# A change to a kernel

A Trainium2 kernel in raw Bass for eight cores. Each change is traced through the code before it is run; then its result is given, and at the end why.

## The inputs

From the reference program:

~~~python
D_MODEL = 2048
BATCH = 4
SEQ = 2048
DEPTH = 1
DEC_BATCH = 32
DEC_SEQ = 16
PAST_LEN = 4096
CHUNK = 64
Q_BLOCK = 128
EPS = 1e-6
MLA_HEADS = 8
Q_LORA = 512
KV_LORA = 512
NOPE_DIM = 128
ROPE_DIM = 64
V_DIM = 128
ROPE_THETA = 10000.0
MLA_SCALE = (NOPE_DIM + ROPE_DIM) ** -0.5
GLA_HEADS = 4
GLA_DK = 128
GLA_DV = 256
GATE_RANK = 16
GATE_TAU = 16.0
MLA_WIDTH = MLA_HEADS * V_DIM
GLA_WIDTH = GLA_HEADS * GLA_DV
MIX_WIDTH = MLA_WIDTH + GLA_WIDTH
IN_SPLITS = (Q_LORA, KV_LORA, ROPE_DIM, GLA_HEADS * GLA_DK, GLA_HEADS * GLA_DK, GLA_WIDTH, GATE_RANK, GLA_WIDTH)
D_IN = Q_LORA + KV_LORA + ROPE_DIM + 2 * GLA_HEADS * GLA_DK + GLA_WIDTH + GATE_RANK + GLA_WIDTH
D_FF = -(-8 * D_MODEL // (3 * 256)) * 256
PLE_DIM = 256
def setup_inputs(seed: int = 0) -> dict:
    key = jax.random.key(seed)
    ks = jax.random.split(key, 32)
    def nrm(k, shape, scale):
        return jax.random.normal(k, shape, jnp.float32) * scale
    def gain(k, n):
        return 1.0 + 0.05 * jax.random.normal(k, (DEPTH, n), jnp.float32)
    return {
        "x_prompt": nrm(ks[0], (BATCH, SEQ, D_MODEL), 1.0),
        "x_sample": nrm(ks[1], (DEC_BATCH, DEC_SEQ, D_MODEL), 1.0),
        "cache_ckv": nrm(ks[2], (DEPTH, DEC_BATCH, PAST_LEN, KV_LORA), 1.0),
        "cache_krope": nrm(ks[3], (DEPTH, DEC_BATCH, PAST_LEN, ROPE_DIM), 1.0),
        "state_gla": nrm(ks[4], (DEPTH, DEC_BATCH, GLA_HEADS, GLA_DK, GLA_DV), 2.0),
        "p_prompt": nrm(ks[5], (DEPTH, BATCH, SEQ, PLE_DIM), 1.0),
        "p_sample": nrm(ks[6], (DEPTH, DEC_BATCH, DEC_SEQ, PLE_DIM), 1.0),
        "g_pre_mix": gain(ks[7], D_MODEL),
        "w_in": nrm(ks[8], (DEPTH, D_MODEL, D_IN), D_MODEL ** -0.5),
        "g_q": gain(ks[9], Q_LORA),
        "w_uq": nrm(ks[10], (DEPTH, Q_LORA, MLA_HEADS * (NOPE_DIM + ROPE_DIM)), Q_LORA ** -0.5),
        "w_uk": nrm(ks[11], (DEPTH, KV_LORA, MLA_HEADS, NOPE_DIM), KV_LORA ** -0.5),
        "g_kv": gain(ks[12], KV_LORA),
        "w_ga": nrm(ks[13], (DEPTH, GATE_RANK, GLA_HEADS * GLA_DK), GATE_RANK ** -0.5),
        "b_ga": nrm(ks[14], (DEPTH, GLA_HEADS * GLA_DK), 0.1),
        "w_uv": nrm(ks[15], (DEPTH, KV_LORA, MLA_HEADS, V_DIM), KV_LORA ** -0.5),
        "g_gla": gain(ks[16], GLA_DV),
        "w_out": nrm(ks[17], (DEPTH, MIX_WIDTH, D_MODEL), MIX_WIDTH ** -0.5),
        "g_post_mix": gain(ks[18], D_MODEL),
        "g_pre_ffn": gain(ks[19], D_MODEL),
        "w_gate": nrm(ks[20], (DEPTH, D_MODEL, D_FF), D_MODEL ** -0.5),
        "w_up": nrm(ks[21], (DEPTH, D_MODEL, D_FF), D_MODEL ** -0.5),
        "w_down": nrm(ks[22], (DEPTH, D_FF, D_MODEL), D_FF ** -0.5),
        "g_post_ffn": gain(ks[23], D_MODEL),
        "w_ple": nrm(ks[24], (DEPTH, PLE_DIM, D_MODEL), PLE_DIM ** -0.5),
        "w_ple_gate": nrm(ks[25], (DEPTH, D_MODEL, D_MODEL), D_MODEL ** -0.5),
    }
~~~

## The kernel

This version passes the check below. Parts that the changes do not touch are left out, as marked.

~~~python
import numpy as np
import concourse.bass as bass
import concourse.mybir as mybir
from concourse.bass_utils import run_bass_kernel_spmd
from contextlib import ExitStack
F32 = mybir.dt.float32
BF16 = mybir.dt.bfloat16
AF = mybir.ActivationFunctionType
ALU = mybir.AluOpType
D = 2048
NOWN = 1088
NNAT = 2112
# ... lines 13 to 18 left out
class Arena:
    def __init__(self, nc, st, nbytes):
        self.nbytes = nbytes
        self.t = st.enter_context(nc.sbuf_tensor("arena", [128, nbytes // 4], F32))
        self.top = 0
    def at(self, off, shape, dt):
        es = 2 if dt == BF16 else 4
        n = int(np.prod(shape))
        nb = (n * es + LINE - 1) // LINE * LINE
        assert off % LINE == 0 and off + nb <= self.nbytes, (off, nb)
        ap = self.t[:, off // 4:(off + nb) // 4]
        if dt == BF16:
            ap = ap.bitcast(BF16)
        ap = ap[:, 0:n]
        if len(shape) == 2:
            ap = ap.rearrange("p (a b) -> p a b", b=shape[1])
        elif len(shape) == 3:
            ap = ap.rearrange("p (a b c) -> p a b c", b=shape[1], c=shape[2])
        self.end = off + nb
        return ap
# ... lines 39 to 42 left out
    def ring(self, n, shape, dt):
        return [self.alloc(shape, dt) for _ in range(n)]
class ConstPack:
# ... lines 46 to 49 left out
    def add(self, name, arr):
# ... lines 51 to 63 left out
def build_consts(p):
# ... lines 65 to 70 left out
    cb.add("ident", np.eye(128))
    cb.add("shift64", np.eye(64, 128, k=64))
    cb.add("Mrev", (u > t) / 16)
    cb.add("Mmid", ((u >= 64) & (u <= t)) / 16 - ((u < 64) & (u > t)) / 16)
    cb.add("Mincl_s", (same & (us <= ts)) / 16)
    cb.add("Mrev_s", (same & (us > ts)) / 16)
    cb.add("ind3", np.concatenate([u >= 0, u < 64, u >= 64], axis=1) / 16)
    cb.add("ind_s", (us // 16 == np.arange(4)[None, :]) / 16)
    cb.add("mask_p", u <= t)
    cb.add("mask_s", same & (us <= ts))
    cb.add("matt", u // 64 <= t // 64)
    cb.add("ones0", np.full((128, 128), float(p)))
    cf.add("rowm_s", us // 16 == np.arange(4)[None, :])
# ... lines 84 to 93 left out
def build_program(cf_off, cf_n, cb_off, cb_n):
# ... lines 95 to 101 left out
    x_ownT = din("x_ownT", [D, NOWN])
# ... lines 103 to 133 left out
    with ExitStack() as st:
        sem = lambda name: st.enter_context(nc.semaphore(name))
        sems = lambda name, n: [sem(f"{name}{i}") for i in range(n)]
        A = Arena(nc, st, 207 * 1024)
# ... lines 138 to 144 left out
        D_X = A.top
        D_RING = D_X + 95744
# ... lines 147 to 158 left out
        def cfv(name, rows=128, c0=0, c1=None):
            o, n = cf_off[name]
            return CF[0:rows, o + c0:o + (n if c1 is None else c1)]
        def cbv(name, rows=128, c0=0, c1=None):
            o, n = cb_off[name]
            return CB[0:rows, o + c0:o + (n if c1 is None else c1)]
# ... lines 165 to 170 left out
        WV = A.ring(2, (16, 512), BF16)
# ... lines 172 to 179 left out
        a_self, d_self = sem("act_step"), sem("dve_step")
        n_self = {"act": 0, "dve": 0}
        stage_end = {e: sem(f"stage_end_{e}") for e in ("act", "dve")}
        s_const, s_cb, s_init = sem("const_loaded"), sem("const_bf16"), sem("zeroed")
# ... lines 184 to 210 left out
        s_x, s_wkg, s_wl = sems("x_loaded", 8), sem("kg_w_loaded"), sems("w_loaded", 16)
        s_wc, s_wk, s_wv, s_wq = s_wl[0:4], s_wl[4], s_wl[5:7], s_wl[7]
        s_sq, s_xss, s_rb, s_xg = sem("x_squared"), sem("x_sum_done"), sem("x_rstd_ready"), sem("x_gained")
        s_cm, s_sqc, s_csum, s_ct1, s_fn = (sem("ckv_done"), sem("ckv_squared"), sem("ckv_sum_done"), sem("ckv_var_ready"),
                                           sem("ckv_rms"))
        s_cfd, s_cb2, s_kg, s_kgb, s_kgt, s_kgT = (sem("ckv_normed"), sem("ckvT_ready"), sem("kg_done"), sem("kg_bf16"),
                                                   sem("kg_transposed"), sem("kgT_ready"))
        s_cst, s_kst, s_rope = sems("ckv_stored", 2), sems("kr_stored", 2), sem("rope_table_loaded")
# ... lines 219 to 367 left out
        def pa_dve(e):
            def gains(G, lo, hi):
                for s in range(GRP[G][0] + lo, GRP[G][0] + hi):
# ... lines 371 to 381 left out
            for G, (s0, ns, T) in enumerate(GRP):
# ... lines 383 to 392 left out
                e.scalar_tensor_tensor(out=fnc[:, 0:w], in0=PS[4][:, 0:w], scalar=EPS * 512 / D, in1=fnc[:, 0:w], op0=ALU.mult,
                                       op1=ALU.add).then_inc(s_ct1, 1)
# ... lines 395 to 424 left out
                k = dve_step(e.tensor_tensor(out=krf[0:T, 0:ns, :], in0=rtc[0:T, 0:ns, :], in1=rts[0:T, 0:ns, :], op=ALU.add))
# ... lines 426 to 443 left out
        at = A.at(mix_at + 15360, (4, 128), BF16)
# ... lines 445 to 467 left out
        s_gate, s_ln, s_la, s_cs, s_ec, s_E, s_eb = (sem("gate_done"), sem("gate_ln"), sem("la_ready"), sem("cumsum_done"),
                                                     sem("decay_cols_done"), sem("decay_ready"), sem("eb_ready"))
        s_p, s_kt, s_vb, s_qt = sem("proj_done"), sem("k_decayed"), sem("v_ready"), sem("q_decayed")
        s_tr, s_kq, s_A, s_at, s_sb = sem("qk_transposed"), sem("qkT_ready"), sem("attn_done"), sem("attn_masked"), sem("state_bf16")
        s_o, s_sqo, s_so, s_rso, s_mx = sem("o_done"), sem("o_squared"), sem("o_sum_done"), sem("o_rms"), sem("o_mixed")
        s_S, s_Ss, s_sm, s_gst = sem("state_added"), sem("state_scaled"), sems("smp_state_loaded", 4), sem("gla_stored")
        s_smb = sem("smp_state_bf16")
# ... lines 475 to 505 left out
        def g_pe(e):
# ... lines 507 to 593 left out
            def update(s, lo=0, hi=None):
# ... lines 595 to 597 left out
                for i_ in range(lo, n_up(s) if hi is None else hi):
# ... lines 599 to 754 left out
        def g_dve(e):
# ... lines 756 to 805 left out
            def state_add(s, lo=0, hi=None):
                e.wait_ge(s_eb, s + 1)
                for i_ in range(lo, n_up(s) if hi is None else hi):
# ... lines 809 to 819 left out
                    for h in (2 * (i_ % 2), 2 * (i_ % 2) + 1):
# ... lines 821 to 824 left out
                        i = e.scalar_tensor_tensor(out=S_f[:, h, :], in0=S_f[:, h, :], scalar=eb_r[s % 2][:, c:c + 1],
                                                   in1=pbank(key)[:, h % 2 * 256:(h % 2 + 1) * 256], op0=ALU.mult, op1=ALU.add)
# ... lines 827 to 886 left out
        s_wuq = sem("uq_w_loaded")
        w_loads_before = lambda place: 2 if place < 4 else 1
        s_bf, s_cqc, s_rsq = sem("own_free"), sem("cq_copied"), sem("rstd_own_ready")
        s_cqs, s_cqv, s_cqr, s_cqn = sem("cq_sum_done"), sem("cq_var_ready"), sem("cq_rms"), sem("cq_normed")
        s_silr = sem("r_silu")
        s_tr2, s_rg, s_px, s_qr = sem("r_scaled"), sem("r_gated"), sem("q_rope_done"), sem("q_rope_ready")
# ... lines 893 to 915 left out
        def own_latents(e, lo, hi):
            for v in range(lo, hi):
# ... lines 918 to 933 left out
        def own_squares(e, lo, hi):
            for v in range(lo, hi):
# ... lines 936 to 950 left out
        def own_copies(e, lo, hi):
            for v in range(lo, hi):
# ... lines 953 to 958 left out
        def own_var(e, gi):
# ... lines 960 to 964 left out
            e.scalar_tensor_tensor(out=fq[:, 0:N], in0=vv[:, 0:N], scalar=512 * EPS, in1=PS[4][:, 0:N], op0=ALU.mult,
                                   op1=ALU.add).then_inc(s_cqv, 1)
# ... lines 967 to 1020 left out
        def q_dve(e):
# ... lines 1022 to 1043 left out
            for n in range(24):
# ... lines 1045 to 1054 left out
                e.tensor_tensor(out=q_ropeT[0:64, h, t0:t0 + N], in0=ta[0:64, 0:N], in1=tb[0:64, 0:N],
                                op=ALU.add).then_inc(s_qr, 1)
        A.top = XT0
        WUK = A.alloc((4, 1024), BF16)
        WUV = A.alloc((4, 1024), BF16)
        K_r = A.ring(2, (2048,), BF16)
        V_r = A.ring(2, (16, 128), BF16)
        ctok_r = A.ring(5, (4, 576), BF16)
        WUKT = A.at(A.top, (8, 512), BF16)
        cT_r = A.ring(2, (5, 512), BF16)
        assert A.top <= wv_at - 16384
        A.top = wv_at - 16384 + 34816
        P_r = A.ring(4, (512,), BF16)
# ... lines 1068 to 1071 left out
        Ps_r = A.ring(2, (512,), BF16)
        Pn = A.alloc((4, 64), BF16)
        pTs_r = A.ring(2, (512,), BF16)
# ... lines 1075 to 1096 left out
        for t, (a, s) in enumerate(SETS):
            if t + 2 < NS:
                ring_use.append(("sc", t + 2))
            if expand_after(a, s) is not None:
                ring_use.append(("ex", a // 2 + 1, expand_after(a, s)))
            x = step_after(a, s)
            if x is not None:
# ... lines 1104 to 1113 left out
        s_wuk, s_wuv, s_wukt = sem("wuk_loaded"), sem("wuv_loaded"), sem("wukT_loaded")
        s_qlat, s_qs, s_qm = sem("qlat_done"), sem("qlat_ready"), sem("q_new_ready")
        s_ex, s_exK, s_exV = sem("expanded"), sem("K_ready"), sem("V_ready")
        s_sc, s_exp, s_msk, s_pv, s_fin = sem("scores_done"), sem("exp_ready"), sem("masked"), sem("pv_done"), sem("mla_mixed")
        s_ct, s_T, s_tA, s_tD = sems("cache_loaded", 5), sem("transposed"), sem("trans_copied_act"), sem("trans_copied_dve")
        s_ssc, s_nb, s_sP, s_al = sem("smp_scores_done"), sem("smp_max_ready"), sem("smp_exp_ready"), sem("smp_alpha_ready")
        s_pvs, s_acc, s_son, s_uv, s_uvA = (sem("smp_pv_done"), sem("smp_acc_ready"), sem("smp_on_ready"), sem("smp_uv_done"),
                                           sem("smp_mixed"))
# ... lines 1122 to 1135 left out
        def c_pool(e):
# ... lines 1137 to 1141 left out
            for c in range(32):
                if c >= 5:
                    e.wait_ge(s_pvs, g_of(c - 5) + 1)
                src = c_all[c // 8].rearrange("(p r) n -> p r n", r=32)[:, c % 8 * 4:c % 8 * 4 + 4, :]
                e.dma_start(out=ctok_r[c % 5], in_=src).then_inc(s_ct[c % 5], 16)
        def c_pe(e):
# ... lines 1148 to 1162 left out
            def scores(t):
                a, s = SETS[t]
                v, h, lo = v_at[("sc", t)], a // 2, lo_of(a, s)
# ... lines 1166 to 1168 left out
                e.matmul(PS[v % 3][:, lo:512], lhsT=K_r[h % 2][:, ks], rhs=q_nopeT[:, h, q_cols(a, s)], start=True, stop=False,
                         skip_group_check=True)
                e.matmul(PS[v % 3][:, lo:512], lhsT=kgT[0:64, ks], rhs=q_ropeT[0:64, h, q_cols(a, s)], start=False,
                         stop=True, skip_group_check=True).then_inc(s_sc, 1)
            def pv(t):
                a, s = SETS[t]
                h, lo, last = a // 2, lo_of(a, s), s == 8 * (a % 2) + 7
# ... lines 1176 to 1183 left out
                p = P_r[t % 4][:, lo:512]
                e.matmul(PS[3][:, lo:512], lhsT=V_r[h % 2][:, s, :], rhs=p, start=s == 0, stop=last, skip_group_check=True)
                e.matmul(PS[4][:, lo:512], lhsT=cbv("ones0") if s == 0 else ones, rhs=p, start=s == 0, stop=last, skip_group_check=True).then_inc(s_pv, 1)
# ... lines 1187 to 1193 left out
            def sample_step(x):
# ... lines 1195 to 1203 left out
                if s_ is not None:
# ... lines 1205 to 1247 left out
                if s_ is not None:
# ... lines 1249 to 1278 left out
            for t, (a, s) in enumerate(SETS):
# ... lines 1280 to 1282 left out
                if expand_after(a, s) is not None:
                    expand(a // 2 + 1, expand_after(a, s))
                if step_after(a, s) is not None:
# ... lines 1286 to 1300 left out
        def c_act(e):
            def exp_set(t):
                a, s = SETS[t]
                lo, v = lo_of(a, s), v_at[("sc", t)]
# ... lines 1305 to 1307 left out
                e.activation(out=P_r[t % 4][:, lo:512], in_=PS[v % 3][:, lo:512], func=AF.Exp,
# ... lines 1309 to 1345 left out
            for t, (a, s) in enumerate(SETS):
# ... lines 1347 to 1349 left out
                if k is not None and k < 4:
                    k_copy(a // 2 + 1, k)
                if step_after(a, s) is not None:
# ... lines 1353 to 1355 left out
        def c_dve(e):
            def mask_set(t):
                a, s = SETS[t]
                if is_masked(a, s):
                    p = P_r[t % 4][:, lo_of(a, s):lo_of(a, s) + 128]
                    e.wait_ge(s_exp, t + 1)
                    e.tensor_tensor(out=p, in0=p, in1=cbv("matt"),
                                    op=ALU.mult).then_inc(s_msk, 1)
            def v_copy(h, k):
                e.wait_ge(s_ex, 8 * h + k + 1)
                e.tensor_copy(out=V_r[h % 2][:, (k - 4) * 4:(k - 3) * 4, :],
                              in_=PS[v_at[("ex", h, k)] % 3].rearrange("p (a b) -> p a b", b=128)).then_inc(s_exV, 1)
            def finish(a, t):
                e.wait_ge(s_pv, t + 1)
                k = dve_step(e.reciprocal(out=rl, in_=PS[4]))
                e.wait_ge(d_self, k)
                e.tensor_tensor(out=mixT[:, a // 2, a % 2 * 512:a % 2 * 512 + 512], in0=PS[3], in1=rl,
                                op=ALU.mult).then_inc(s_fin, 1)
            def sample_step(x):
                for u in trans_of_step(x):
                    if u % 2 == 1:
                        e.wait_ge(s_T, u + 1)
                        o, i = trans_out(u)
                        e.tensor_copy(out=o, in_=i).then_inc(s_tD, 1)
                g = x - 1
                if 0 <= g < NG:
                    w = 16 if g % 9 == 0 else 512
                    e.wait_ge(s_ssc, g + 1)
                    k = dve_step(e.reduce_max(out=mxc[:, g:g + 1], in_=PS[v_at[("S", g)] % 3][:, 0:w], axis=mybir.AxisListType.X))
                    e.wait_ge(d_self, k)
                    if g % 9 == 0:
                        e.tensor_scalar(out=nbc[:, g:g + 1], in0=mxc[:, g:g + 1], scalar1=-MLA_SCALE, scalar2=None,
                                        op0=ALU.mult).then_inc(s_nb, 1)
                    else:
                        e.wait_ge(s_nb, g)
                        e.tensor_scalar(out=nbc[:, g:g + 1], in0=mxc[:, g:g + 1], scalar1=-MLA_SCALE,
                                        scalar2=nbc[:, g - 1:g], op0=ALU.mult, op1=ALU.min).then_inc(s_nb, 1)
                g = x - 2
                if not 0 <= g < NG:
                    return
                e.wait_ge(s_pvs, g + 1)
                if g % 9 == 0:
                    k = dve_step(e.tensor_copy(out=lc[:, g:g + 1], in_=rsc[:, g:g + 1]))
                    e.tensor_copy(out=acc, in_=PS[7]).then_inc(s_acc, 1)
                    return
                e.wait_ge(s_al, n_alpha(g))
                e.wait_ge(s_acc, g)
                k = dve_step(e.tensor_scalar(out=lc[:, g:g + 1], in0=lc[:, g - 1:g], scalar1=alc[:, g:g + 1],
                                             scalar2=rsc[:, g:g + 1], op0=ALU.mult, op1=ALU.add))
                e.scalar_tensor_tensor(out=acc, in0=acc, scalar=alc[:, g:g + 1], in1=PS[7], op0=ALU.mult,
                                       op1=ALU.add).then_inc(s_acc, 1)
                if g % 9 == 8:
                    e.wait_ge(d_self, k)
                    k = dve_step(e.reciprocal(out=lc[:, g:g + 1], in_=lc[:, g:g + 1]))
                    e.wait_ge(d_self, k)
                    e.wait_ge(s_acc, g + 1)
                    e.tensor_scalar(out=onb_s, in0=acc, scalar1=lc[:, g:g + 1], scalar2=None, op0=ALU.mult).then_inc(s_son, 1)
            e.wait_ge(s_bf, 36)
            e.wait_ge(s_qr, 24)
            e.memset(Pn, 0.0).then_inc(s_qm, 1)
            e.tensor_copy(out=q_m[0:64].rearrange("p s (h t) -> p s h t", t=16),
                          in_=q_ropeT[0:64, 0:8, 1024:1088].rearrange("p h (s t) -> p s h t", t=16)).then_inc(s_qm, 1)
            e.wait_ge(s_qlat, 6)
            e.tensor_copy(out=ckvn[0:64, :], in_=PSB[2][0:64, 0:512]).then_inc(s_qm, 1)
            for k in range(4, 8):
                v_copy(0, k)
            mask_set(0)
            mask_set(1)
            for t, (a, s) in enumerate(SETS):
                if t + 2 < NS:
                    mask_set(t + 2)
                if s == 8 * (a % 2) + 7:
                    finish(a, t)
                k = expand_after(a, s)
                if k is not None and k >= 4:
                    v_copy(a // 2 + 1, k)
                if step_after(a, s) is not None:
                    sample_step(step_after(a, s))
            e.wait_ge(s_fin, 16)
            e.memset(rl[:, 0:1], 0.0).then_inc(stage_end["dve"], 1)
        RING = D_RING
        XT = D_X
        slot = lambda s: A.at(RING + s * 4096, (16, 128), BF16)
# ... lines 1439 to 1445 stand in the diff
        hB = A.at(XT + 58880, (16, 576), F32)
        foA = A.at(mix_at, (16, 512), F32)
# ... lines 1448 to 1456 stand in the diff
        pg_x = [A.at(XT + 35840 + i * 4096, (16, 128), BF16) for i in range(2)]
        pg_x += [A.at(XT + 63488 + i * 4096, (16, 128), BF16) for i in range(7)]
        COL = {"A": slice(0, 512), "B": slice(512, 1024), "R": slice(1024, 1088)}
        WID = {"A": 512, "B": 512, "R": 64}
# ... lines 1461 to 1467 stand in the diff
        GSEQ = skew(0, PG0) + abr(PG0, 16)
        non_r = lambda seq, ix: sum(1 for _, c in seq[:ix + 1] if c != "R")
        t_wo, t_gu = lambda d: d, lambda m, x: 16 + 2 * m + x
        t_dn, t_pg = lambda d, q: 104 + 3 * d + q, lambda d: 152 + d
        KQ = [16, 16, 12]
        place = [t % 16 for t in range(104)] + [t % 7 for t in range(48)]
        before = [max([u for u in range(t) if place[u] == place[t]], default=-1) for t in range(152)]
        nth = [w_loads_before(place[t]) + sum(1 for u in range(t + 1) if place[u] == place[t]) for t in range(152)]
        pg_slot = {d: (6 if d == 2 else d - 3) for d in range(2, 9)}
        pg_occ = {d: (t_dn(13, 2) if d == 2 else t_dn(14, 0) + d - 3) for d in range(2, 9)}
        pg_own = {0: 0, 1: 1, **{d: d - 7 for d in range(9, 16)}}
        pgw = lambda d: slot(pg_slot[d]) if d in pg_slot else pg_x[pg_own[d]]
        last_A = lambda seq: max(ix for ix, (d, c) in enumerate(seq) if c == "A")
        s_plw = sem("ple_loaded")
# ... lines 1482 to 1488 stand in the diff
        s_g, s_sig, s_gz, s_y, s_ys = sem("pg_done"), sem("sig_ready"), sem("pg_free"), sem("y_ready"), sem("y_stored")
        hview = lambda n: hA[:, n, :] if n < 16 else hB[:, n - 16, :]
        foview = lambda n: foA[:, n, :] if n < 16 else foB[:, n - 16, :]
        h2view = lambda n: h2A[:, n, :] if n < 16 else h2B[:, n - 16, :]
        gcols = lambda n: (slice(0, 512), 512) if n < 16 else (slice(512, 1088), 576)
        outA = lambda v, d, c: v(d) if c == "A" else (v(16 + d)[:, 0:512] if c == "B" else v(16 + d)[:, 512:576])
        rs_of = lambda n: rs[:, gcols(n)[0]]
# ... lines 1496 to 1517 stand in the diff
                e.dma_start(out=y_outT[d * 128:(d + 1) * 128, COL[c]], in_=outA(foview, d, c)).then_inc(s_ys, 16)
            e.wait_ge(s_ys, 16 * 48)
        def d_pool(e):
            def w_load(t, dst, src):
                if before[t] >= 0:
                    e.wait_ge(s_wd, before[t] + 1)
                e.dma_start(out=dst, in_=src).then_inc(s_wl[place[t]], 16)
            after_stage(e, 1)
            for d in range(16):
                w_load(t_wo(d), slot(d), w_out_t[d].rearrange("p (k c) -> p k c", c=128))
            for m in range(44):
                for x in range(2):
                    t = t_gu(m, x)
                    w_load(t, slot(place[t]), w_gu_t[2 * m + x].rearrange("p (k c) -> p k c", c=128))
            for d in range(16):
                for q in range(3):
# ... lines 1534 to 1540 stand in the diff
                src = w_pg_t[d].rearrange("p (k c) -> p k c", c=128)
                if d in pg_slot:
                    e.wait_ge(s_wd, pg_occ[d] + 1)
                    e.dma_start(out=pgw(d), in_=src).then_inc(s_wl[pg_slot[d]], 16)
                else:
                    if d == 9:
# ... lines 1547 to 1552 stand in the diff
                e.wait_ge(ready, ix + 1)
                e.matmul(PS[SUMB[c]][:, 0:WID[c]], lhsT=ones, rhs=ring[ix % len(ring)][:, 0:WID[c]], start=ix == cs[0],
                         stop=ix == cs[-1], skip_group_check=True).then_inc(done, 1)
            def h_sum(n):
                e.wait_ge(s_hsq, n + 1)
                d, q = n % 16, sqh_r[n % 4]
                if n < 16:
                    i = e.matmul(PS[5], lhsT=ones, rhs=q[:, 0:512], start=d == 0, stop=d == 15, skip_group_check=True)
                else:
                    e.matmul(PS[6], lhsT=ones, rhs=q[:, 0:512], start=d == 0, stop=d == 15, skip_group_check=True)
                    i = e.matmul(PS[7][:, 0:64], lhsT=ones, rhs=q[:, 512:576], start=d == 0, stop=d == 15,
                                 skip_group_check=True)
                i.then_inc(s_hsum, 1)
            after_stage(e, 1)
            for ix, (d, c) in enumerate(WSEQ):
                if c == "A":
                    e.wait_ge(s_wl[d], 16 * nth[t_wo(d)])
                if ix >= 5:
                    e.wait_ge(s_ev, ix - 4)
# ... lines 1572 to 1585 stand in the diff
                if c == "R":
                    g, u = g[:, 0:64], g[:, 64:128]
                if ix == FS:
                    e.wait_ge(s_f, 2)
                if ix >= 3:
                    e.wait_ge(s_gu, ix - 2)
                for x, ps in ((0, g), (1, u)):
                    t = t_gu(m, x)
                    if c == "A":
                        e.wait_ge(s_wl[place[t]], 16 * nth[t])
                    for k in range(16):
                        i = e.matmul(ps, lhsT=slot(place[t])[:, k, :], rhs=fT[:, k, COL[c]], start=k == 0 and (x == 0 or c != "R"),
                                     stop=k == 15, skip_group_check=True)
                    if c == "R":
                        i.then_inc(s_wd, 1)
                if c != "R":
                    i.then_inc(s_ff, 1)
                if 1 <= ix <= 4:
                    for n in range(16 + 4 * (ix - 1), 16 + 4 * ix):
                        h_sum(n)
            for ix, (d, c) in enumerate(DSEQ):
                if ix < 3:
                    e.wait_ge(s_gu, 130 + ix)
                if ix >= 5:
                    e.wait_ge(s_ev2, ix - 4)
                act = actA if c == "A" else (actB[:, :, 0:512] if c == "B" else actB[:, :, 512:576])
                for k in range(44):
                    t = t_dn(d, k // 16)
                    if c == "A" and k % 16 == 0:
                        e.wait_ge(s_wl[place[t]], 16 * nth[t])
                    i = e.matmul(PS[ix % 5][:, 0:WID[c]], lhsT=slot(place[t])[:, k % 16, :], rhs=act[:, k, :], start=k == 0,
# ... lines 1617 to 1627 stand in the diff
                if ix == 0:
                    e.wait_ge(s_ev2, 48)
                    e.wait_ge(s_plw, 32)
                    e.wait_ge(s_h2b, 16)
                if ix == PG0:
                    e.wait_ge(s_h2b, 32)
                if ix >= 3:
                    e.wait_ge(s_gz, ix - 2)
                if c == "A" and d in pg_slot:
                    e.wait_ge(s_wl[pg_slot[d]], 16 * (n_loads(pg_slot[d]) + 1))
                elif c == "A":
                    e.wait_ge(s_wl[7 + pg_own[d]], 16 * (n_loads(7 + pg_own[d]) + 1))
                for k in range(16):
                    e.matmul(z, lhsT=pgw(d)[:, k, :], rhs=h2[:, k, :], start=k == 0, stop=k == 15, skip_group_check=True)
                for k in range(2):
                    i = e.matmul(pe, lhsT=wpl[:, k, d * 128:(d + 1) * 128], rhs=pT[:, k, COL[c]], start=k == 0, stop=k == 1,
                                 skip_group_check=True)
                i.then_inc(s_g, 1)
        def d_act(e):
            def rstd(parts, lo, hi):
                for bank, c0, w in parts:
                    k = act_step(e.activation(out=rs[:, c0:c0 + w], in_=PS[bank][:, 0:w], func=AF.Ln, scale=1.0 / D, bias=EPS))
                e.wait_ge(a_self, k)
                e.activation(out=rs[:, lo:hi], in_=rs[:, lo:hi], func=AF.Exp, scale=-0.5).then_inc(s_rs, 1)
            def rstd_A():
                rstd([(5, 0, 512)], 0, 512)
            def rstd_B():
                rstd([(6, 512, 512), (7, 1024, 64)], 512, 1088)
            def h_square(n):
                w = gcols(n)[1]
                e.wait_ge(s_h, n + 1)
                if n >= 4:
                    e.wait_ge(s_hsum, n - 3)
                e.activation(out=sqh_r[n % 4][:, 0:w], in_=hview(n), func=AF.Square).then_inc(s_hsq, 1)
            def evac(seq, ix, view, om, w_done, ring, done, copied):
                d, c = seq[ix]
                if c == "R":
                    e.wait_ge(s_wd, w_done(d))
                else:
                    e.wait_ge(om, non_r(seq, ix))
                ps = PS[ix % 5][:, 0:WID[c]]
                e.copy(out=outA(view, d, c), in_=ps)
                if ix >= len(ring):
                    e.wait_ge(done, ix - len(ring) + 1)
                e.activation(out=ring[ix % len(ring)][:, 0:WID[c]], in_=ps, func=AF.Square).then_inc(copied, 1)
            after_stage(e, 1)
            for ix, (d, c) in enumerate(WSEQ):
                evac(WSEQ, ix, hview, s_om, lambda d: t_wo(d) + 1, sq_r, s_sum, s_ev)
                step = d - WS
                if c != "R" or step < 0:
                    continue
                if step == 0:
                    e.wait_ge(s_sum, last_A(WSEQ) + 1)
                    rstd_A()
                elif 2 <= step < 6:
                    for n in range(4 * (step - 2), 4 * (step - 2) + 4):
                        h_square(n)
                elif step == 6:
                    e.wait_ge(s_hsum, 16)
                    rstd_A()
            e.wait_ge(s_sum, 48)
            rstd_B()
            for ix, (m, c) in enumerate(FSEQ):
                if c == "R":
                    e.wait_ge(s_wd, t_gu(m, 1) + 1)
                else:
                    e.wait_ge(s_ff, non_r(FSEQ, ix))
                if ix >= 2:
                    e.wait_ge(s_gu, ix - 1)
                w = WID[c]
                e.activation(out=sg_r[ix % 2][:, 0:w], in_=PS[ix % 3 * 2][:, 0:w], func=AF.Silu).then_inc(s_silu, 1)
                if ix < 4:
                    for n in range(16 + 4 * ix, 20 + 4 * ix):
                        h_square(n)
                if ix == 4:
                    e.wait_ge(s_hsum, 32)
                    rstd_B()
            e.wait_ge(s_gu, 132)
            def h2_cast(n):
                e.wait_ge(s_h2, n + 1)
                e.copy(out=h2view(n), in_=foview(n)).then_inc(s_h2b, 1)
            for ix, (d, c) in enumerate(DSEQ):
                evac(DSEQ, ix, foview, s_om2, lambda d: t_dn(d, 2) + 1, sq2_r, s_sum2, s_ev2)
                if ix == last_A(DSEQ):
                    e.wait_ge(s_sum2, ix + 1)
                    rstd_A()
                    for n in range(5):
                        h2_cast(n)
                if ix == last_A(DSEQ) + 2:
                    for n in range(5, 16):
                        h2_cast(n)
            e.wait_ge(s_sum2, 48)
            rstd_B()
# ... lines 1721 to 1729 stand in the diff
                w = WID[c]
                e.activation(out=sg_r[ix % 2][:, 0:w], in_=PS[ix % 3 * 2][:, 0:w], func=AF.Sigmoid).then_inc(s_sig, 1)
        def d_dve(e):
            def scaled(n, view, g0, r):
                e.wait_ge(s_rs, r)
                return dve_step(e.scalar_tensor_tensor(out=view(n), in0=view(n), scalar=GV[:, g0 + n % 16:g0 + n % 16 + 1],
# ... lines 1736 to 1745 stand in the diff
                    k2 = scaled(n + 1, hview, 38, r) if n + 1 < hi else 0
                    residual(n, k, hview, xr_r, n_use(n), s_h)
                    k = k2
            def h2_tiles(lo, hi, r):
                k = scaled(lo, foview, 54, r)
                for n in range(lo, hi):
                    k2 = scaled(n + 1, foview, 54, r) if n + 1 < hi else 0
                    residual(n, k, foview, hr_r, n_use2(n), s_h2)
                    k = k2
            def f_tiles(lo, r):
                e.wait_ge(s_rs, r)
                for n in range(lo, lo + 16):
                    i = e.scalar_tensor_tensor(out=fT[:, n % 16, gcols(n)[0]], in0=hview(n),
                                               scalar=GV[:, 16 + n % 16:17 + n % 16], in1=rs_of(n), op0=ALU.mult, op1=ALU.mult)
                i.then_inc(s_f, 1)
            def gated(ix):
                m, c = FSEQ[ix]
                e.wait_ge(s_silu, ix + 1)
                u = PS[ix % 3 * 2][:, 64:128] if c == "R" else PS[ix % 3 * 2 + 1]
                o = actA[:, m, :] if c == "A" else (actB[:, m, 0:512] if c == "B" else actB[:, m, 512:576])
                e.tensor_tensor(out=o, in0=sg_r[ix % 2][:, 0:WID[c]], in1=u, op=ALU.mult).then_inc(s_gu, 1)
            after_stage(e, 1)
            h_tiles(0, 16, 1)
            e.wait_ge(s_h, 16)
            f_tiles(0, 2)
            for ix in range(4):
                h_tiles(16 + 4 * ix, 20 + 4 * ix, 3)
                gated(ix)
            gated(4)
            e.wait_ge(s_h, 32)
            f_tiles(16, 4)
            e.wait_ge(s_hst, 16 * 32)
            for ix in range(5, len(FSEQ)):
                gated(ix)
            h2_tiles(0, 16, 5)
# ... lines 1781 to 1788 stand in the diff
                    e.wait_ge(s_h2, 32)
                w = WID[c]
                e.wait_ge(s_sig, ix + 1)
                sg = sg_r[ix % 2][:, 0:w]
                e.tensor_tensor(out=sg, in0=sg, in1=PS[ix % 3 * 2 + 1][:, 0:w], op=ALU.mult).then_inc(s_gz, 1)
                e.wait_ge(s_gz, ix + 1)
                if c == "A":
                    e.wait_ge(s_h2b, 16)
                y = outA(foview, d, c)
                e.tensor_tensor(out=y, in0=y, in1=sg, op=ALU.add).then_inc(s_y, 1)
        with nc.Block() as block:
            @block.sync
            def _(e):
                pa_sp(e)
                g_sp(e)
                q_sp(e)
                d_sp(e)
            @block.tensor
            def _(e):
                pa_pe(e)
                g_pe(e)
                q_pe(e)
                c_pe(e)
                d_pe(e)
            @block.scalar
            def _(e):
                pa_act(e)
                g_act(e)
                q_act(e)
                c_act(e)
                d_act(e)
            @block.vector
            def _(e):
                pa_dve(e)
                g_dve(e)
                q_dve(e)
                c_dve(e)
                d_dve(e)
            @block.gpsimd
            def _(e):
                pa_pool(e)
                q_pool(e)
                c_pool(e)
                d_pool(e)
    return nc
_CACHE = {}
def _prep_inputs(inp):
    f32 = lambda a: np.ascontiguousarray(np.asarray(a, dtype=np.float32))
    xp = f32(inp["x_prompt"])
    xsm = f32(inp["x_sample"])
    pp = f32(inp["p_prompt"])[0]
    psm = f32(inp["p_sample"])[0]
    cck = f32(inp["cache_ckv"])[0]
    ckr = f32(inp["cache_krope"])[0]
    stg = f32(inp["state_gla"])[0]
    g = lambda k: f32(inp[k])[0]
    gvec = np.concatenate([g("g_pre_mix").reshape(16, 128).T, g("g_pre_ffn").reshape(16, 128).T,
                           g("g_q").reshape(4, 128).T, g("g_gla").reshape(2, 128).T,
                           g("g_post_mix").reshape(16, 128).T, g("g_post_ffn").reshape(16, 128).T,
                           g("g_kv").reshape(4, 128).T], axis=1)
    w_in = g("w_in")
    rows = lambda w: f32(w.reshape(-1, 128, w.shape[1]).transpose(1, 0, 2).reshape(128, -1))
    w_uq = g("w_uq").reshape(512, 8, 192)
    w_rot = np.concatenate([w_uq[:, :, 160:192], w_uq[:, :, 128:160]], axis=2).reshape(512, 512)
    tiles = lambda w, k, n: f32(w.reshape(k, 128, n, 128).transpose(2, 1, 0, 3).reshape(n, 128, k * 128))
    w_gu = np.stack([tiles(g("w_gate"), 16, 44), tiles(g("w_up"), 16, 44)], axis=1).reshape(88, 128, 2048)
    shared = {
        "gvec": f32(gvec),
        "w_c_t": tiles(w_in[:, 512:1024], 16, 4), "w_cq_t": tiles(w_in[:, 0:512], 16, 4),
        "w_r_t": tiles(w_in[:, 3152:4176], 16, 8), "w_k_t": rows(w_in[:, 1600:2112]), "w_q_t": rows(w_in[:, 1088:1600]),
        "w_v_t": np.stack([rows(w_in[:, 2112:2624]), rows(w_in[:, 2624:3136])]),
        "w_kg_t": rows(np.concatenate([w_in[:, 1024:1088], w_in[:, 3136:3152]], axis=1)),
        "w_uq_t": rows(np.concatenate([w_uq.reshape(512, 1536), w_rot], axis=1)),
        "w_ukT": f32(g("w_uk").transpose(2, 1, 0).reshape(128, 4096)),
        "w_uk": f32(g("w_uk").reshape(512, 1024)), "w_uv": f32(g("w_uv").reshape(512, 1024)),
        "w_ga": f32(np.concatenate([g("w_ga"), g("b_ga")[None, :]], axis=0)),
        "w_out_t": tiles(g("w_out"), 16, 16), "w_gu_t": f32(w_gu), "w_down_t": tiles(g("w_down"), 44, 16),
        "w_ple": g("w_ple"), "w_pg_t": tiles(g("w_ple_gate"), 16, 16),
    }
    maps = []
    for c in range(8):
# ... lines 1870 to 1877 left out
        m["x_ownT"] = f32(np.concatenate([blocks[own].reshape(1024, D), xs_c], axis=0).T)
# ... lines 1879 to 1894 left out
def kernel(**inp):
# ... lines 1896 to 1898 left out
    R = res.results
# ... lines 1900 to 1907 left out
    for c in range(8):
        b, p = c // 2, c % 2
        r = R[c]
# ... lines 1911 to 1925 left out
~~~

## The check

Each version is built for the chip and then run in the instruction-level simulator with its race detector on. The run must end, and the outputs must be finite and agree with the reference within bounds. A version can fail by a data race, a semaphore race, a deadlock, NaN or inf, wrong values, a read of memory that it has not written, or a refusal by the build. The simulator fills memory that was never written with NaN and refuses most reads of bytes that still belong to an earlier tile.

## Change 1, to the kernel above

~~~diff
--- before.py
+++ after.py
@@ -1439,7 +1439,7 @@
         fT = mixT
         actA = A.at(XT, (44, 512), BF16)
         actB = A.at(XT + 45056, (44, 576), BF16)
-        xr_r = [A.at(XT + 7168 + i * 2304, (576,), F32) for i in range(3)]
+        xr_r = [A.at(XT + i * 2304, (576,), F32) for i in range(5)]
         sq_r = [A.at(XT + 14080 + i * 1152, (576,), BF16) for i in range(4)]
         sqh_r = [A.at(XT + 18688 + i * 1152, (576,), BF16) for i in range(4)]
         hA = A.at(XT + 26112, (16, 512), F32)
@@ -1448,9 +1448,10 @@
         foB = A.at(RING + 7 * 4096, (16, 576), F32)
         rs = A.at(RING + 65536, (1088,), F32)
         sg_r = [A.at(RING + 65536 + 4352 + i * 2048, (512,), F32) for i in range(2)]
-        sq2_r = [A.at(RING + 65536 + 4352 + i * 1152, (576,), BF16) for i in range(3)]
+        sq2_r = [A.at(RING + 65536 + 4352 + i * 1024, (512,), BF16) for i in range(4)]
         h2A = A.at(XT, (16, 512), BF16)
-        hr_r = [A.at(XT + 16384 + i * 2304, (576,), F32) for i in range(3)]
+        hr_r = [A.at(RING + 65536 + 8448 + i * 2304, (576,), F32) for i in range(2)]
+        hr_r += [A.at(XT + 16384 + i * 2304, (576,), F32) for i in range(3)]
         wpl = A.at(XT + 23296, (2, 2048), BF16)
         pT = A.at(XT + 31488, (2, NOWN), BF16)
         h2B = A.at(XT + 45056, (16, 576), BF16)
@@ -1461,7 +1462,7 @@
         SUMB = {"A": 5, "B": 6, "R": 7}
         abr = lambda lo, hi: [(d, c) for d in range(lo, hi) for c in "ABR"]
         skew = lambda lo, hi: [(d, "A") for d in range(lo, hi)] + [(d, c) for d in range(lo, hi) for c in "BR"]
-        WS, FS, PG0 = 6, 7, 8
+        WS, FS, PG0 = 6, 7, 10
         WSEQ = abr(0, WS) + skew(WS, 16)
         FSEQ = skew(0, FS) + abr(FS, 44)
         DSEQ = abr(0, 14) + skew(14, 16)
@@ -1482,7 +1483,7 @@
         n_loads = lambda p: w_loads_before(p) + sum(1 for t in range(152) if place[t] == p)
         s_wd, s_om, s_ev, s_sum = sem("d_w_done"), sem("out_done"), sem("out_copied"), sem("sum_done")
         s_rs, s_h, s_hsq, s_hsum, s_f = sem("rstd_ready"), sem("h_ready"), sem("h_squared"), sem("h_sum_done"), sem("f_ready")
-        s_xr, s_hst = sems("res_loaded", 3), sem("h_stored")
+        s_xr, s_hst = sems("res_loaded", 5), sem("h_stored")
         s_ff, s_silu, s_gu = sem("ff_done"), sem("silu_ready"), sem("gated_ready")
         s_om2, s_ev2, s_sum2, s_h2, s_h2b = (sem("down_done"), sem("down_copied"), sem("sum2_done"), sem("h2_ready"),
                                              sem("h2_bf16"))
@@ -1496,22 +1497,23 @@
         def d_sp(e):
             def res_load(n, src):
                 cs, w = gcols(n)
-                e.dma_start(out=(xr_r if src is x_ownT else hr_r)[n % 3][:, 0:w],
-                            in_=src[n % 16 * 128:(n % 16 + 1) * 128, cs]).then_inc(s_xr[n % 3], 16)
+                e.dma_start(out=(xr_r if src is x_ownT else hr_r)[n % 5][:, 0:w],
+                            in_=src[n % 16 * 128:(n % 16 + 1) * 128, cs]).then_inc(s_xr[n % 5], 16)
             after_stage(e, 1)
-            for n in range(3):
+            for n in range(5):
                 res_load(n, x_ownT)
             for n in range(32):
                 cs, w = gcols(n)
                 e.wait_ge(s_h, n + 1)
-                if n + 3 < 32:
-                    res_load(n + 3, x_ownT)
+                if n + 5 < 32:
+                    res_load(n + 5, x_ownT)
                 e.dma_start(out=h_dram[n % 16 * 128:(n % 16 + 1) * 128, cs], in_=hview(n)).then_inc(s_hst, 16)
             e.wait_ge(s_hst, 16 * 32)
-            e.wait_ge(s_om2, non_r(DSEQ, last_A(DSEQ)))
             for n in range(32):
-                if n >= 3:
-                    e.wait_ge(s_h2, n - 2)
+                if n == 2:
+                    e.wait_ge(s_om2, non_r(DSEQ, last_A(DSEQ)))
+                if n >= 5:
+                    e.wait_ge(s_h2, n - 4)
                 res_load(n, h_dram)
             for ix, (d, c) in enumerate(GSEQ):
                 e.wait_ge(s_y, ix + 1)
@@ -1534,7 +1536,7 @@
                     t = t_dn(d, q)
                     w_load(t, slot(place[t])[:, 0:KQ[q], :],
                            w_down_t[d][:, q * 2048:q * 2048 + KQ[q] * 128].rearrange("p (k c) -> p k c", c=128))
-            e.wait_ge(s_om2, non_r(DSEQ, last_A(DSEQ)))
+            e.wait_ge(s_h2, 6)
             e.dma_start(out=wpl, in_=w_ple.rearrange("(k p) n -> p k n", p=128)).then_inc(s_plw, 16)
             e.dma_start(out=pT, in_=p_ownT.rearrange("(k p) n -> p k n", p=128)).then_inc(s_plw, 16)
             for d in range(16):
@@ -1547,6 +1549,9 @@
                         e.wait_ge(s_wd, 152)
                     e.dma_start(out=pgw(d), in_=src).then_inc(s_wl[7 + pg_own[d]], 16)
         def d_pe(e):
+            def sums_at(seq, ix):
+                lo = max([x for x in range(ix) if seq[x][1] != "R"], default=0)
+                return range(lo, ix)
             def sum_sq(seq, ix, ready, ring, done):
                 d, c = seq[ix]
                 cs = [i for i, (_, x) in enumerate(seq) if x == c]
@@ -1572,14 +1577,16 @@
                 for k in range(16):
                     i = e.matmul(PS[ix % 5][:, 0:WID[c]], lhsT=slot(d)[:, k, :], rhs=mixT[:, k, COL[c]], start=k == 0,
                                  stop=k == 15, skip_group_check=True)
-                    if k == 7 and ix:
-                        sum_sq(WSEQ, ix - 1, s_ev, sq_r, s_sum)
+                    if k == 7 and c != "R":
+                        for x in sums_at(WSEQ, ix):
+                            sum_sq(WSEQ, x, s_ev, sq_r, s_sum)
                 i.then_inc(s_wd if c == "R" else s_om, 1)
                 step = d - WS
                 if c == "R" and 3 <= step < 7:
                     for n in range(4 * (step - 3), 4 * (step - 3) + 4):
                         h_sum(n)
-            sum_sq(WSEQ, 47, s_ev, sq_r, s_sum)
+            for x in sums_at(WSEQ, 48):
+                sum_sq(WSEQ, x, s_ev, sq_r, s_sum)
             e.wait_ge(s_f, 1)
             for ix, (m, c) in enumerate(FSEQ):
                 g, u = PS[ix % 3 * 2], PS[ix % 3 * 2 + 1]
@@ -1617,11 +1624,13 @@
                                  stop=k == 43, skip_group_check=True)
                     if c == "R" and k in (15, 31, 43):
                         i.then_inc(s_wd, 1)
-                    if k == 11 and ix:
-                        sum_sq(DSEQ, ix - 1, s_ev2, sq2_r, s_sum2)
+                    if k == 11 and c != "R":
+                        for x in sums_at(DSEQ, ix):
+                            sum_sq(DSEQ, x, s_ev2, sq2_r, s_sum2)
                 if c != "R":
                     i.then_inc(s_om2, 1)
-            sum_sq(DSEQ, 47, s_ev2, sq2_r, s_sum2)
+            for x in sums_at(DSEQ, 48):
+                sum_sq(DSEQ, x, s_ev2, sq2_r, s_sum2)
             for ix, (d, c) in enumerate(GSEQ):
                 z, pe = PS[ix % 3 * 2][:, 0:WID[c]], PS[ix % 3 * 2 + 1][:, 0:WID[c]]
                 h2 = h2A if c == "A" else (h2B[:, :, 0:512] if c == "B" else h2B[:, :, 512:576])
@@ -1721,9 +1730,9 @@
             nB = 16
             for ix, (d, c) in enumerate(GSEQ):
                 if ix < PG0:
-                    for n in range(nB, min(nB + 3, 32)):
+                    for n in range(nB, min(nB + 2, 32)):
                         h2_cast(n)
-                    nB = min(nB + 3, 32)
+                    nB = min(nB + 2, 32)
                 e.wait_ge(s_g, ix + 1)
                 if ix >= 2:
                     e.wait_ge(s_y, ix - 1)
@@ -1736,10 +1745,10 @@
                                                        in1=rs_of(n), op0=ALU.mult, op1=ALU.mult))
             def residual(n, k, view, ring, use, out):
                 e.wait_ge(d_self, k)
-                e.wait_ge(s_xr[n % 3], 16 * use)
-                e.tensor_tensor(out=view(n), in0=view(n), in1=ring[n % 3][:, 0:gcols(n)[1]], op=ALU.add).then_inc(out, 1)
-            n_use = lambda n: n // 3 + 1
-            n_use2 = lambda n: n // 3 + 1 + (11 if n % 3 < 2 else 10)
+                e.wait_ge(s_xr[n % 5], 16 * use)
+                e.tensor_tensor(out=view(n), in0=view(n), in1=ring[n % 5][:, 0:gcols(n)[1]], op=ALU.add).then_inc(out, 1)
+            n_use = lambda n: n // 5 + 1
+            n_use2 = lambda n: n // 5 + 1 + (7 if n % 5 < 2 else 6)
             def h_tiles(lo, hi, r):
                 k = scaled(lo, hview, 38, r)
                 for n in range(lo, hi):
@@ -1781,8 +1790,8 @@
             n = 16
             for ix, (d, c) in enumerate(GSEQ):
                 if n < 32 and ix < PG0:
-                    h2_tiles(n, min(n + 3, 32), 6)
-                    n = min(n + 3, 32)
+                    h2_tiles(n, min(n + 2, 32), 6)
+                    n = min(n + 2, 32)
                 if ix == 0:
                     e.wait_ge(s_h2, 16)
                 if ix == PG0:
~~~

### Trace

1. Hunks in order.
- `xr_r`: three slots at XT+7168 become five from XT+0.
- `sq2_r`: three slots of 1152 bytes become four of 1024. `hr_r`: two slots at RING+73984 plus three at XT+16384.
- `PG0`: 8 to 10.
- `s_xr`: five semaphores.
- `d_sp`: ring modulus 5, prefetch 5; the wait on `s_om2` moves from before the reload loop to n == 2.
- `d_pool`: the `wpl`/`pT` loads wait on `s_h2` 6 instead of `s_om2`.
- `d_pe`: `sums_at` batches the square sums at non-R entries of WSEQ and DSEQ.
- `d_act`, `d_dve`: chunks of 2 instead of 3 in the GSEQ loop; `residual`, `n_use`, `n_use2` on modulus 5.

2. Addresses for `xr_r`. A slot is 576 fp32 = 2304 bytes. The five slots are XT+0..2304, 2304..4608, 4608..6912, 6912..9216 and 9216..11520. `sq_r` starts at XT+14080, `sqh_r` ends at 23296, `hA` starts at 26112, so none of these is touched. `actA = A.at(XT, (44, 512), BF16)` puts row m at XT+1024m, so rows 0 to 10 and part of 11 share bytes with the ring. Old slots began at 7168, which is 7 rows. Is any `actA` row written while the ring is live?

3. First look at the loads. SP issues loads 0..4, then after `e.wait_ge(s_h, n + 1)` it issues load n+5. Load 5 (slot 0) follows s_h 1, which tile 0's residual raises after reading slot 0. Middle trip n = 15: s_h 16, then load 20 into slot 20 % 5 = 0, width 576, all of XT+0..2304. Last: n = 26 issues load 31 into slot 1. Each reload is ordered behind the earlier reader of its own slot.

4. Now the other writer. DVE runs
`for ix in range(4): h_tiles(16 + 4 * ix, 20 + 4 * ix, 3)` then `gated(ix)`.
For ix = 0: tiles 16..19 wait on `s_xr[1]`..`s_xr[4]`. Then `gated(0)`, with FSEQ[0] = (0, "A"), writes `actA[:, 0, :]`, XT+0..1024. Load 20 targets XT+0..2304 and was released by s_h 16, before tiles 16..19. Its consumer is `residual(20)`, which comes after `gated(0)`.

5. Does something order load 20 with `gated(0)`? `gated` waits only on `s_silu` 1. ACT raises it after `s_ff` 1, which PE raises after its matmuls behind `s_f` 1 and weight semaphores. `s_f` 1 comes from DVE `f_tiles(0, 2)`. DVE's own last waits on the ring are `s_xr[1..4]` for 16..19; slot 0's wait for tile 20 is `16 * n_use(20)` = 80, met only in the following `h_tiles(20, 24, 3)`. DMA completion is not FIFO, and the Trainium skill's DMA page says only the full increment shows that the data has landed. So nothing joins load 20's completion to `gated(0)`: two writes to XT+0..1024 without order.

6. The values do not escape either. If the load lands first, as its early issue suggests, `gated(0)` overwrites the first 256 floats of tile 20's x, and `residual(20)` adds bf16 pairs read as fp32. If it lands second, `actA` row 0 holds x. In any case load 25 (slot 0, released by s_h 21) later rewrites row 0 before the down projection reads it. Trip ix = 1 writes row 1 at XT+1024..2048, in slot 0 too, beside load 25; the pattern repeats. So the overlap is met on every schedule.

7. Could the order of WSEQ, before this point, fail first? `sums_at`: ix 0 gives range(0,0); ix 1 gives [0]; ix 3 gives [1,2]; ix 4 gives [3]; ix 6 gives [4,5]; ix 48 gives [46,47]. Each entry is summed once, in order. ACT's square at ix 5 needs `s_sum` 2, given by PE in ix 3, which needs `s_ev` 3. At ix 6 PE needs `s_ev` 6; ACT's evac 5 needs `s_wd` from PE ix 5 and `s_sum` 2, both earlier. No cycle. At step 0, ACT needs `s_sum` 28 after evac 29; entry 27 is summed in ix 28. At step 3, `h_square(4)` needs h_sum(0), issued by PE after ix 35, whose sum needs only evacs ACT has completed. This closes.

8. The count of `s_xr`: residues 0 and 1 get 7 loads out of 32, the rest 6; `n_use2` adds 7 for residue < 2, else 6. Consistent.

9. DSEQ side. `sq2_r` four slots end at RING+65536+8448, where `hr_r[0]` begins; WID is at most 512, so 512 columns suffice. `hr_r[0:2]` end at RING+78592; the old last named byte here was 73984. D_X is in a left-out line, so the total against 211968 cannot be formed. Loads 0 and 1 precede the `s_om2` wait but do not lie in `actA`. Slots 2..4 at XT+16384..23296 lie in `actA` and come after it. `s_h2` 6 implies load 5, which SP issued after `s_om2`, so `wpl` is covered. ACT at ix 43 waits `s_sum2` 44, given in PE's ix 44, whose bank wait is `s_ev2` 40: no cycle.

10. GSEQ: ten trips of two cover tiles 16..31 by ix 7, before PG0 = 10, for the DVE tiles and ACT casts alike. PE's `s_h2b` 32 at ix 10 is reachable. This closes.

11. Weighing. The count, ring and sum changes hold as printed. The move of `xr_r` onto `actA` rows 0..4 puts the DMA of tile 20 and the DVE write of `gated(0)` on the same bytes with no wait between them; the detector should report that first. Wrong values would follow from the same overlap but are met later, in the outputs. The forecast is a data race.

Verdict before the run: it fails with a data race (chance of passing: 3 in 100).

### Result

The version failed with a data race.

~~~text
RaceCondition: Single-core race (core 0)
WRITE(arena) without proper synchronization with prior op WRITE(arena) that updates res_loaded0 to 80, but this WRITE only waited on res_loaded0 >= 64. The prior op is SDMA packets on HWDGE queue of SP (qSPDynamicHW) engines 0,1,2,3,4,5,6,7,8,9,10,11,12,13,14,15 (#74 on engine 0).
Prior Instruction I-174 :  SP DMACopy out=[dt.float32@arena_set+8848:[[52992, 128], [1, 576]]] in=[dt.float32@x_ownT_set+557568:[[1088, 128], [1, 576]]] queue=qSPDynamicHW mode=Copy oob_is_err=True cce_op=AluOpType.bypass single_packet=False ant_dge_precooked=True  update:S[res_loaded0]+=16
Current Instruction I-21691 : DVE TensorTensor out=[dt.bfloat16@arena_set+17696:[[105984, 128], [1, 512]]] in=[dt.float32@arena_set+50256:[[52992, 128], [1, 512]], dt.float32@ps1_set:[[512, 128], [1, 512]]] op=AluOpType.mult  update:S[gated_ready]++1
~~~

## Trying a fix

Step 5 of the trace found it. I-174 is load 20 (`res_loaded0` to 80), I-21691 is `gated(0)`; fp32 offset 8848 and bf16 offset 17696 are both byte 35392. The repair keeps all five slots off rows 0 to 4 of `actA`, which `gated(0)` to `gated(4)` write.

~~~diff
--- before.py
+++ after.py
@@ -1440,7 +1440,8 @@
         actA = A.at(XT, (44, 512), BF16)
         actB = A.at(XT + 45056, (44, 576), BF16)
-        xr_r = [A.at(XT + i * 2304, (576,), F32) for i in range(5)]
-        sq_r = [A.at(XT + 14080 + i * 1152, (576,), BF16) for i in range(4)]
-        sqh_r = [A.at(XT + 18688 + i * 1152, (576,), BF16) for i in range(4)]
+        xr_r = [A.at(XT + 5120 + i * 2304, (576,), F32) for i in range(4)]
+        xr_r += [A.at(XT + 23552, (576,), F32)]
+        sq_r = [A.at(XT + 14336 + i * 1152, (576,), BF16) for i in range(4)]
+        sqh_r = [A.at(XT + 18944 + i * 1152, (576,), BF16) for i in range(4)]
         hA = A.at(XT + 26112, (16, 512), F32)
         hB = A.at(XT + 58880, (16, 576), F32)
~~~

Four slots span XT+5120 to 14336, `sq_r` reaches 18944, `sqh_r` 23552, and the fifth slot ends at 25856, below `hA` at 26112. Row 4 ends at 5120, and `gated(5)` follows the wait for `s_h` 32, so the race closes. All offsets remain multiples of 128. The remaining risk is an earlier-stage buffer in left-out lines, or a fault in the reload ring or `PG0` that this one hid; the recounted waits close. Chance of passing: 85 in 100.

The patched version passed the check.

The run confirms that the race is gone in the simulator; the patched version was not run on a chip. The patch cures the fault by placement and adds no wait. It keeps the five slots, the prefetch of five and all the counts, and gives up no overlap; it uses 2560 of the 2816 free bytes below `hA`. The `PG0`, `sums_at` and `hr_r` hunks passed together with it, and no run tested them alone.

## Why change 1 failed

The rule comes from the code and the Trainium skill's DMA page: a DMA's data has landed only at its full semaphore count, and before `gated(0)` DVE has waited on `s_xr[0]` only to 64, while load 20 takes it to 80. Before the change, the ring's start at XT+7168 protected these lines: the `gated` calls interleaved with `h_tiles` write rows 0 to 3, which end at XT+4096.

A chip's result would be wrong too (not run).

The trace in hindsight. The forecast was right, for the right cause. Steps 4 and 5 decided it.

Three slips, none decisive. Step 10: "ten trips of two cover tiles 16..31 by ix 7" miscounts the trips: sixteen tiles take eight, ix 0 to 7, and the last two of the ten have no tile left; its end at ix 7 is right. Step 11: "`actA` rows 0..4" names too few rows for the ring and too many for the writes beside its loads; the ring covers rows 0 to 10 and part of 11 (step 2), and `gated` writes rows 0 to 2 while a load can still be in flight, since `gated(3)` comes after `h_tiles(28, 32, 3)` has waited for the last load.

Step 9: "D_X is in a left-out line" is false; `D_X = A.top` is printed, and it is the allocations that set `A.top` that stand in left-out lines, so the space was left open. The message gives `D_X` as 35392, since slot 0 and row 0 both start there, so `RING` is 131136 and `hr_r[1]` ends at 209728, within 211968. The patched version's pass bears out steps 7 to 10 for the simulator, apart from these slips.

To carry over. When a DMA ring is moved or enlarged over bytes that another buffer shares, list every write to that buffer issued before a ring load is known to have landed and been read, and find the wait that joins that load's full count and its last read to the write. A load issued after such a write, as load 25 is after `gated(0)`, must instead wait for the last read of what was written.
